# A change to a kernel

A Trainium2 kernel in raw Bass. Each change is traced through the code before it is run; then its result is given, and at the end why.

## The inputs

From the reference program:

~~~python
D_MODEL = 1024
BATCH = 1
SEQ = 1024
DEPTH = 1
DEC_BATCH = 8
DEC_SEQ = 8
PAST_LEN = 8192
PAGE_SIZE = 128
MIX_WIDTH = D_MODEL
C_CONV = MIX_WIDTH // 2
C_RWKV = MIX_WIDTH - C_CONV
HEAD_DIM = 64
N_HEADS = C_RWKV // HEAD_DIM
CONV_WIDTH = 31
D_DECAY_LORA = 64
D_AAA_LORA = 64
D_GATE_LORA = 128
D_SHIFT = 3 * C_RWKV + D_DECAY_LORA + D_AAA_LORA + D_GATE_LORA
D_IN = 2 * C_CONV + D_SHIFT
N_EXPERT_GROUPS = 4
EXPERTS_PER_GROUP = 8
TOP_K = 2
D_EXPERT = 256
RMS_EPS = 1e-6
LN_EPS = 1e-5
GN_EPS = 64e-5
RWKV_SPLITS = (C_RWKV, 2 * C_RWKV, 3 * C_RWKV, 3 * C_RWKV + D_DECAY_LORA,
               3 * C_RWKV + D_DECAY_LORA + D_AAA_LORA)
kernel_name = "hymba_conformer_rwkv7_hiermoe_step"
~~~

The reference program's inputs, by name, type and shape:

~~~text
x_prompt: float32 [1, 1024, 1024]
x_sample: float32 [8, 8, 1024]
state_conv: float32 [1, 8, 30, 512]
state_shift: float32 [1, 8, 1792]
state_wkv: float32 [1, 8, 8, 64, 64]
norm1_g: float32 [1, 1024]
w_in: float32 [1, 1024, 2816]
conv_w: float32 [1, 31, 512]
conv_b: float32 [1, 512]
conv_ln_g: float32 [1, 512]
conv_ln_b: float32 [1, 512]
mu_shift: float32 [1, 1792]
w0: float32 [1, 512]
w_decay_up: float32 [1, 64, 512]
a0: float32 [1, 512]
w_aaa_up: float32 [1, 64, 512]
w_gate_up: float32 [1, 128, 512]
k_k: float32 [1, 512]
k_a: float32 [1, 512]
r_k: float32 [1, 512]
gn_g: float32 [1, 512]
gn_b: float32 [1, 512]
w_out: float32 [1, 1024, 1024]
norm2_g: float32 [1, 1024]
w_router_group: float32 [1, 1024, 4]
b_router_group: float32 [1, 4]
w_router_expert: float32 [1, 1024, 32]
b_router_expert: float32 [1, 32]
w_exp_gate: float32 [1, 4, 8, 1024, 256]
w_exp_up: float32 [1, 4, 8, 1024, 256]
w_exp_down: float32 [1, 4, 8, 256, 1024]
norm_f_g: float32 [1024]
~~~

## The kernel

This version passes the check below. Parts that the changes do not touch are left out, as marked.

~~~python
from contextlib import ExitStack
import numpy as np
import concourse.bass as bass
from concourse import mybir
F32 = mybir.dt.float32
U32 = mybir.dt.uint32
ALU = mybir.AluOpType
ACT = mybir.ActivationFunctionType
AX = mybir.AxisListType
P = 128
D = 1024
DC = D // P
SEQ = 1024
SB, ST = 8, 8
NS = SB * ST
N = SEQ + NS
NT = SEQ // P + 1
C = 512
CT = C // P
HD = 64
W = 31
HB = W - 1
DS = 1792
ZT = DS // P
# ... lines 25 to 28 left out
TOPK = 2
# ... lines 30 to 38 left out
LV = 6
LV8 = 3
PR = {}
# ... lines 42 to 44 left out
NPR = sum(c for _, c in PR.values())
# ... lines 46 to 49 left out
def rows_of(i):
    return P if i < NT - 1 else NS
def hybrid_decoder_step(nc, x_prompt, x_sample, state_conv, state_shift, state_wkv, norm1_g, w_in, conv_w, conv_b,
# ... lines 53 to 57 left out
    with ctx:
        def sb(name, shape, dt=F32):
            return ctx.enter_context(nc.sbuf_tensor(name, shape, dt))
        def sem(name):
            return ctx.enter_context(nc.semaphore(name))
        xn2_rows = nc.dram_tensor("xn2_rows", (N, D), F32, kind="Internal").ap()
        y_rows = nc.dram_tensor("y_rows", (N * TOPK, D), F32, kind="Internal").ap()
        ident = sb("ident", [P, P])
        tri_cum = sb("tri_cum", [P, 2, 2, 64])
        tri_cum8 = sb("tri_cum8", [NS, 2, 64])
        mask_ar = sb("mask_ar", [P, 2, 64])
        mask_ar8 = sb("mask_ar8", [P, 2, 64])
        mask_lv = sb("mask_lv", [P, LV, 64])
        mask_lv0t = sb("mask_lv0t", [P, 64])
        seqmask = sb("seqmask", [P, SB, 64])
        rowmask = sb("rowmask", [P, SB])
# ... lines 74 to 78 left out
        before = sb("before", [P, P])
# ... lines 80 to 85 left out
        gain = sb("gain", [P, D])
# ... lines 87 to 89 left out
        stat = sb("stat", [P, 8, NT])
        ARENA = 46900
        arena = sb("arena", [P, ARENA])
        def at(off, *shape):
            n = int(np.prod(shape))
            assert off + n <= ARENA, (off, n)
            v = arena[:, off:off + n]
            if len(shape) > 1:
                names = "abcdef"[:len(shape)]
                v = v.rearrange(f"p ({' '.join(names)}) -> p {' '.join(names)}",
                                **{k: s for k, s in zip(names[1:], shape[1:])})
            return v
        O_ZS = 0
        O_XN = O_ZS + ZT * N
        O_R1 = O_XN + DC * N
        O_HX = O_R1
        O_WIN = O_HX + CT * HXW
        O_XR = O_WIN + 6 * DC * P
        O_CO = O_XR + 5 * D
        O_EX = O_CO + CT * N
# ... lines 110 to 117 left out
        O_LD = O_CO
        ld_prm = at(O_LD, P)
        ld_cw = at(O_LD + P, P)
        ld_shift = at(O_LD + 2 * P, DS)
        ld_conv = at(O_LD + 2 * P + DS, 2, C)
# ... lines 123 to 125 left out
        ps = ctx.enter_context(nc.psum_tensor("ps", [P, 8, 512], F32))
        sgw = at(O_WIN, NT, C)
        yT = at(O_WIN, NT, CT, P)
# ... lines 129 to 141 left out
        off = [O_HX]
        def take(*shape):
            v = at(off[0], *shape)
            off[0] += int(np.prod(shape))
            return v
        lwst = take(C)
        vst = take(CT, P)
        e_in = [take(CT, P), at(O_EX + CT * 64, CT, P)]
        e_ex, e_neg = take(CT, P), take(CT, P)
        AR = [take(CT, 2, P), at(O_EX + CT * 64 + CT * P, CT, 2, P)]
        bt, kt = take(CT, P), take(CT, P)
        btok = take(2, CT, 64)
        assert off[0] <= O_WIN
        off[0] = O_XR
        MM = take(2, CT, 64)
        ktok = take(2, CT, 64)
        vtok = take(2, CT, 64)
        GB = take(2, CT, 2, 64)
        GK = take(2, CT, 2, 64)
        RHS, UU = take(CT, 64), take(CT, 64)
        assert off[0] <= O_XR + 5 * D
        off[0] = O_WIN + NT * C
        X = take(2, CT, 64)
        XT = take(2, CT, P)
# ... lines 166 to 177 stand in the diff
        wout = at(O_XN, DC, D)
        xres = [at(O_HX + s * D, D) for s in range(3)]
        hres = at(O_ZS, NT, D)
        off[0] = O_ZS + NT * D
        xn2 = [take(D) for _ in range(2)]
        x2T = [take(DC, P) for _ in range(2)]
        squares2 = take(D)
        assert off[0] <= O_XN
# ... lines 186 to 193 left out
        off[0] = O_EX + 330
# ... lines 195 to 201 left out
        off[0] = O_CO
# ... lines 203 to 215 left out
        off[0] = O_RT + 224
# ... lines 217 to 230 left out
        assert O_XN + UN * WSZ <= O_CO
        off[0] = O_ZS + NT * D
        xgT = [take(DC, P) for _ in range(2)]
        ye = [take(D) for _ in range(2)]
        gs, gu = take(F), take(F)
        hT = take(2, P)
        assert off[0] <= O_XN
        off[0] = O_XN + UN * WSZ
# ... lines 239 to 247 stand in the diff
        pool_chain = sem("pool_chain")
        dve_chain = sem("dve_chain")
        tables_in = sem("tables_in")
        tables_psum = sem("tables_psum")
# ... lines 252 to 254 left out
        sq_done, ms_done, std_done, xn_done = sem("sq_done"), sem("ms_done"), sem("std_done"), sem("xn_done")
# ... lines 256 to 273 left out
        c_in, c_psum, e_done, prod_done = sem("c_in"), sem("c_psum"), sem("e_done"), sem("prod_done")
        prod2_done = sem("prod2_done")
        tok_psum, tok_act, tok_dve = sem("tok_psum"), sem("tok_act"), sem("tok_dve")
        gb_psum, gk_psum, gb_done, gk_done, pt_done = (sem(n) for n in ("gb_psum", "gk_psum", "gb_done", "gk_done",
                                                                        "pt_done"))
        x1t_done, m_psum, m_done, x_psum, x_done, xt_act = (sem(n) for n in (
            "x1t_done", "m_psum", "m_done", "x_psum", "x_done", "xt_act"))
        MC, MD, XC, TC = 2 * (LV + 1), 2 * LV + 1, 2 * (LV - 1), LV - 1
        rhs_psum, rhs_done, u_psum, u_done = (sem(n) for n in ("rhs_psum", "rhs_done", "u_psum", "u_done"))
        s_psum, s_sum, s_done, y_psum, y_done = (sem(n) for n in ("s_psum", "s_sum", "s_done", "y_psum", "y_done"))
# ... lines 284 to 290 left out
        fin_psum, fin_copied, fin_stored = sem("fin_psum"), sem("fin_copied"), sem("fin_stored")
        s_loaded, s8_psum, s8_in = sem("s_loaded"), sem("s8_psum"), sem("s8_in")
        a8_done, uv8_done, s8_done = sem("a8_done"), sem("uv8_done"), sem("s8_done")
# ... lines 294 to 299 left out
        tables2_in = sem("tables2_in")
# ... lines 301 to 315 left out
        xg_in = [sem(f"xg_in{s}") for s in range(UN)]
        ye_out = [sem(f"ye_out{s}") for s in range(2)]
# ... lines 318 to 324 stand in the diff
            last = engine.value_load(last_turn[0:1, 0:1], min_val=NE // UN - 1, max_val=NTILE_X // UN - 1)
            with engine.Fori(0, last) as t:
# ... lines 327 to 333 left out
        def _(sp):
            def load_x(i):
# ... lines 336 to 338 left out
                sp.dma_start(x_in[i % 3][0:rows_of(i), :], src).then_inc(x_loaded[i % 3], 16)
            load_x(0)
            sp.dma_start(gain[:, :], norm1_g[0, :].partition_broadcast(P)).then_inc(gain1_in, 16)
            load_x(1)
            load_x(2)
            for vec, name in ((mu_shift, "mu"), (k_k, "k_k"), (k_a, "k_a"), (r_k, "r_k"), (a0, "a0"), (gn_g, "gn_g"),
                              (gn_b, "gn_b"), (conv_b, "conv_b"), (conv_ln_g, "ln_g"), (conv_ln_b, "ln_b")):
                r0, n = PR[name]
                sp.dma_start(ld_prm[r0:r0 + n, :], vec[0, :].rearrange("(t p) -> t p", p=P)).then_inc(tables_in, 16)
            sp.dma_start(ld_cw[0:W * CT, :], conv_w[0].rearrange("k (c p) -> (k c) p", p=P)).then_inc(tables_in, 16)
            sp.dma_start(ld_shift[0:SB, :], state_shift[0]).then_inc(tables_in, 16)
            sc = state_conv[0].rearrange("(h b) k c -> h (b k) c", h=2)
            for h in range(2):
                sp.dma_start(ld_conv[0:4 * HB, h, :], sc[h]).then_inc(tables_in, 16)
            sp.dma_start(w0_all[:, :], w0[0, :].partition_broadcast(P)).then_inc(tables_in, 16)
            sp.dma_start(w_da[0:64, :], w_decay_up[0]).then_inc(tables_in, 16)
            sp.dma_start(w_da[64:128, :], w_aaa_up[0]).then_inc(tables_in, 16)
            sp.dma_start(w_g[:, :], w_gate_up[0]).then_inc(tables_in, 16)
# ... lines 357 to 367 left out
            sp.dma_start(new_conv_p[0, 0], conv_tail[0:HB, 0, :]).then_inc(tails_out, 16)
            for g, (b0, b1) in enumerate(TG):
# ... lines 370 to 401 stand in the diff
                if i >= 3:
                    sp.wait_ge(h_done, i - 2)
                src = x_prompt[0, i * P:(i + 1) * P, :] if i < NT - 1 else x_sample.rearrange("b t d -> (b t) d")
                sp.dma_start(xres[i % 3][0:r, :], src).then_inc(x_loaded[i % 3], 16)
                if i >= 2:
                    j = i - 2
                    sp.wait_ge(xn2_done, j + 1)
                    sp.dma_start(xn2_rows[j * P:j * P + rows_of(j), :], xn2[j % 2][0:rows_of(j), :])\
# ... lines 410 to 431 left out
            sp.dma_start(gain[:, :], norm_f_g.partition_broadcast(P)).then_inc(tables2_in, 16)
# ... lines 433 to 435 left out
            y_pairs = y_rows.rearrange("(n k) d -> n k d", k=TOPK)
            def result_out(i):
                r = rows_of(i)
                sp.wait_ge(fin_done, i + 1)
                dst = y_prompt[0, i * P:(i + 1) * P, :] if i < NT - 1 else y_sample.rearrange("b t d -> (b t) d")
# ... lines 441 to 452 stand in the diff
            sp.wait_ge(fin_stored, 32 * (CT + 1))
            sp.wait_ge(tails_out, 16 * (3 + SB))
        N_TABLES = 18
        @block.gpsimd
        def _(pool):
            step = [0]
            def link(ins):
                step[0] += 1
                ins.then_inc(pool_chain, 1)
                pool.wait_ge(pool_chain, step[0])
            def select(v, cmp, base, cm, pattern, fill=0.0):
                link(pool.affine_select(out=v, in_=v, compare_op=cmp, fill=fill, base=base, pattern=pattern,
# ... lines 465 to 470 stand in the diff
            for e in range(2):
                select(tri_cum[:, e, :, :], ALU.is_ge, 0, 1, [[-64, 2], [0, 64]])
# ... lines 473 to 475 left out
            for e in range(2):
                select(tri_cum8[:, e, :], ALU.is_ge, 0, 1, [[-ST, SB], [0, ST]])
# ... lines 478 to 519 left out
            pool.affine_select(out=before[:, :], in_=before[:, :], compare_op=ALU.is_ge, fill=0.0, base=-1,
                               pattern=[[1, P]], channel_multiplier=-1).then_inc(const_ready, 1)
            for j in range(ZT):
# ... lines 523 to 526 left out
                pool.tensor_copy(lastz[:, zt, 1:1 + SB], zbuf[j % 2][:, 1 + SEQ:].rearrange(
                    "p (b t) -> p b t", b=SB)[:, :, ST]).then_inc(last_done, 1)
# ... lines 529 to 606 left out
        def _(act):
            def square(i):
                r = rows_of(i)
                act.wait_ge(x_loaded[i % 3], 16 * (i // 3 + 1))
                act.activation(squares[0:r, :], x_in[i % 3][0:r, :], ACT.Square,
                               accum_out=stat[0:r, 0, i:i + 1]).then_inc(sq_done, 1)
# ... lines 613 to 709 left out
            def tok_copies(i, r):
                for j, (dst, b) in enumerate(((vtok, 0), (btok, 1), (ktok, 0))):
# ... lines 712 to 714 left out
                    act.activation(dst[64:128, 0, :, :], src[0:64, :, 64:128], ACT.Copy).then_inc(tok_act, 1)
# ... lines 716 to 719 left out
            def xt_copy(m):
# ... lines 721 to 723 left out
                act.activation(XT[64:128, 0, :, 64:128], src[:, :, 64:128], ACT.Copy).then_inc(xt_act, 1)
            def rhs_copy(n):
                act.wait_ge(rhs_psum, n + 1)
                act.activation(RHS, banks(2)[:, 0:CT * 64].rearrange("p (h n) -> p h n", h=CT), ACT.Copy)\
                    .then_inc(rhs_done, 1)
            def y_copy(i, n, c):
                act.wait_ge(y_psum, n + 1)
                act.activation(yT[:, bass.ds(i, 1), :, c * 64:c * 64 + 64].rearrange("p a h n -> p (a h) n"),
                               banks(4)[:, 0:CT * 64].rearrange("p (h n) -> p h n", h=CT), ACT.Copy)\
                    .then_inc(y_done, 1)
            act.wait_ge(co_done, CT)
            act.sem_inc(y_done, 1)
            def act_turn(i, q, next_r):
# ... lines 737 to 746 left out
                for c in range(2):
                    rhs_copy(2 * i + c)
                    y_copy(i, 2 * i + c, c)
# ... lines 750 to 778 stand in the diff
                    act.wait_ge(gvar_part, hp)
                for m, (y3, flat) in enumerate(pieces(yT, gn_sq, hp)):
                    ins = act.activation(flat, y3, ACT.Square)
                ins.then_inc(gsq_done, 1)
            act.wait_ge(gvar_done, 1)
            act.activation(gn_rstd[0:8, :], gn_rstd[0:8, :], ACT.Sqrt).then_inc(gstd_done, 1)
            def square2(i):
                r = rows_of(i)
                act.wait_ge(h_done, i + 1)
                act.activation(squares2[0:r, :], hres[0:r, i, :], ACT.Square, accum_out=stat[0:r, 4, i:i + 1])\
                    .then_inc(sq_done, 1)
                act.wait_ge(ms_done, NT + i + 1)
                act.activation(stat[0:r, 6, i:i + 1], stat[0:r, 5, i:i + 1], ACT.Sqrt).then_inc(std_done, 1)
            def copy_T2(i):
# ... lines 793 to 796 left out
                act.activation(x2T[i % 2][:, 0:4, 0:r], banks(4).rearrange("p (c n) -> p c n", c=4)[:, :, 0:r],
                               ACT.Copy).then_inc(xT_act, 1)
# ... lines 799 to 815 left out
            def act_step(turn, s, ahead):
# ... lines 817 to 823 left out
                act.activation(ye[s % 2][:, 0:512], banks(5), ACT.Copy).then_inc(ye_act, 1)
            copy_xg(0, 0)
            sigmoid(0, 0)
# ... lines 827 to 854 stand in the diff
                if i >= 2:
                    pe.wait_ge(xT_act, i - 1)
                    pe.wait_ge(xT_dve, i - 1)
                for c in range(DC):
# ... lines 859 to 864 stand in the diff
            for q in range(MT):
# ... lines 866 to 875 left out
                for n0 in range(0, N, 512):
                    n1 = min(n0 + 512, N)
                    for c in range(DC):
# ... lines 879 to 884 stand in the diff
                else:
                    pe.wait_ge(last_done, ZT)
                    pe.wait_ge(hx_ready, CT)
                for j, src in enumerate(srcs):
                    ins = pe.transpose(dst[0:src.shape[1], j * P:(j + 1) * P], src, ident[:, :])
# ... lines 890 to 929 left out
            pe.wait_ge(conv_tap, 2 * CT * W)
# ... lines 931 to 975 left out
            def pairs(dst, lhs, rhs):
                for hp in range(CT):
                    ins = pe.matmul(dst[:, hp * 64:hp * 64 + 64], lhs[:, hp, :], rhs[:, hp, :], start=True, stop=True)
                return ins
# ... lines 980 to 998 left out
            def invert(i, chunks, levels, meanwhile=None):
# ... lines 1000 to 1004 left out
                for k in range(1, levels):
# ... lines 1006 to 1017 left out
                    for c in range(chunks):
# ... lines 1019 to 1021 left out
                        elif c == 0:
                            pe.wait_ge(xt_act, TC * i + k - 1)
                        pairs(banks(6 + c)[:, 256:512], XT[:, c, :, :], MM[:, c, :, :]).then_inc(x_psum, 1)
# ... lines 1025 to 1036 left out
            def chain(i, q, c):
                n = 2 * i + c
                t0 = c * 64
                if c == 0:
                    pe.wait_ge(m_done, MD * i + MD)
                    pe.wait_ge(xt_act, TC * i + TC)
                    pe.wait_ge(tok_act, 3 * i + 3)
# ... lines 1044 to 1053 left out
                if c:
                    pe.wait_ge(y_done, n + 1)
# ... lines 1056 to 1060 left out
                pairs(banks(3), XT[:, c, :, :], RHS).then_inc(u_psum, 1)
                group(banks(5), [(lambda p, hp: ktok[p:p + 64, c, hp, :], lambda p, hp: vtok[p:p + 64, c, hp, :])],
                      last=False)
                pe.wait_ge(u_done, n + 1)
                group(banks(5), [(lambda p, hp: btok[p:p + 64, c, hp, :], lambda p, hp: UU[p:p + 64, hp, :])],
                      fresh=False).then_inc(s_psum, 1)
                group(banks(4), [(lambda p, hp: UU[p:p + 64, hp, :], lambda p, hp: GB[p:p + 64, c, hp, 1, :])],
                      fresh=False).then_inc(y_psum, 1)
# ... lines 1069 to 1077 left out
            pe.wait_ge(tok_act, 3 * (NT - 1))
            pe.wait_ge(tok_dve, 3 * (NT - 1))
# ... lines 1080 to 1138 stand in the diff
                    n1 = min(n0 + 512, N)
                    if src is not None:
                        rhs = src[:, n0:n1]
                    elif n1 < N:
                        rhs = yT[:, n0 // P:n1 // P, hp, :]
                    else:
                        rhs = yT[:, NT - 1, hp, 0:NS]
# ... lines 1146 to 1168 left out
            pe.wait_ge(tables2_in, 16 * 6)
            def project(i):
# ... lines 1171 to 1173 left out
                for half in range(2):
                    for c in range(2 * CT):
                        lhs = co[:, c, i * P:i * P + r] if c < CT else yT[:, i, c - CT, 0:r]
# ... lines 1177 to 1215 left out
            for k in range(TOPK):
                for i in range(NT):
# ... lines 1218 to 1220 left out
                    pe.matmul(banks(6)[:, 0:2 * NCOL], r_os[n % 2][0:r, :], r_ot[n % 2][0:r, :, :].rearrange(
                        "p a n -> p (a n)"), start=(n == 0), stop=(n == TOPK * NT - 1)).then_inc(onehot_used, 1)
# ... lines 1223 to 1261 left out
        def _(dve):
            step = [0]
            def link(ins):
                step[0] += 1
                ins.then_inc(dve_chain, 1)
# ... lines 1267 to 1276 stand in the diff
                dve.tensor_scalar(stat[0:r, 1, i:i + 1], stat[0:r, 0, i:i + 1], 1.0 / D, RMS_EPS, ALU.mult, ALU.add)\
                    .then_inc(ms_done, 1)
            def scale(i):
                r = rows_of(i)
                dve.wait_ge(std_done, i + 1)
                link(dve.reciprocal(stat[0:r, 3, i:i + 1], stat[0:r, 2, i:i + 1]))
# ... lines 1283 to 1296 left out
            for i in range(NT):
                if i + 1 < NT:
                    mean_square(i + 1)
# ... lines 1300 to 1306 stand in the diff
                    dve.tensor_copy(cw[:, :, :].rearrange("p k c -> p (k c)"), tb[:, 64:64 + W * CT])
                    dve.tensor_copy(shift0[:, :, :].rearrange("p t b -> p (t b)"), tb[:, 192:192 + ZT * SB])
                    for h in range(2):
                        for c in range(CT):
                            ins = dve.tensor_copy(
                                hx[:, c, HB + SEQ:].rearrange("p (b k) -> p b k", b=SB)[:, 4 * h:4 * h + 4, 0:HB],
                                banks(4 + h)[:, c * 4 * HB:(c + 1) * 4 * HB].rearrange("p (b k) -> p b k", b=4))
                    link(ins)
# ... lines 1315 to 1320 stand in the diff
                for _ in range(n):
                    if done[0] == len(taps):
# ... lines 1323 to 1460 left out
            def u_copy(n):
                dve.wait_ge(u_psum, n + 1)
                dve.tensor_copy(UU, banks(3)[:, 0:CT * 64].rearrange("p (h n) -> p h n", h=CT)).then_inc(u_done, 1)
            def new_state(n, q, c):
                dve.wait_ge(s_psum, n + 1)
# ... lines 1466 to 1471 left out
            def dve_turn(i, q, next_r):
# ... lines 1473 to 1486 left out
                for c in range(2):
                    u_copy(2 * i + c)
                    new_state(2 * i + c, q, c)
            scaled_a(0, 0, P)
# ... lines 1491 to 1521 stand in the diff
                    ins = dve.tensor_tensor(y3, y3, mean, ALU.subtract)
                ins.then_inc(gdev_done, 1)
# ... lines 1524 to 1561 left out
            def norm2(i):
                r = rows_of(i)
                dve.wait_ge(sq_done, NT + i + 1)
                dve.tensor_scalar(stat[0:r, 5, i:i + 1], stat[0:r, 4, i:i + 1], 1.0 / D, RMS_EPS, ALU.mult, ALU.add)\
                    .then_inc(ms_done, 1)
                dve.wait_ge(std_done, NT + i + 1)
                link(dve.reciprocal(stat[0:r, 6, i:i + 1], stat[0:r, 6, i:i + 1]))
                if i == 0:
                    dve.wait_ge(tables2_in, 16 * 6)
# ... lines 1571 to 1644 left out
            flat = "p k i e -> p (k i) e"
# ... lines 1646 to 1694 left out
            dve.wait_ge(onehot_used, TOPK * NT)
# ... lines 1696 to 1721 left out
            copy_xg(0, 0)
# ... lines 1723 to 1750 stand in the diff
        'b_router_expert', 'w_exp_gate', 'w_exp_up', 'w_exp_down', 'norm_f_g']
_OUTS = [((1, SEQ, D), 'float32'), ((SB, ST, D), 'float32'), ((1, 1, HB, C), 'float32'), ((1, 1, DS), 'float32'),
         ((1, 1, 2 * CT, HD, HD), 'float32'), ((1, SB, HB, C), 'float32'), ((1, SB, DS), 'float32'),
         ((1, SB, 2 * CT, HD, HD), 'float32')]
def kernel(**inputs):
# ... lines 1756 to 1761 left out
    for name in _INS:
        a = _np.ascontiguousarray(inputs[name])
        arrays[f"in_{name}_dram"] = a
        args.append(nc.dram_tensor(f"in_{name}_dram", a.shape, _mybir.dt.from_np(a.dtype), kind="ExternalInput").ap())
    for i, (shape, dtype) in enumerate(_OUTS):
        dt = _mybir.dt.from_np(_np.dtype(dtype))
        args.append(nc.dram_tensor(f"out_{i}_dram", shape, dt, kind="ExternalOutput").ap())
# ... lines 1769 to 1771 left out
~~~

## The check

Each version is built for the chip and then run in the instruction-level simulator with its race detector on. The run must end, and the outputs must be finite and agree with the reference within bounds. A version can fail by a data race, a semaphore race, a deadlock, NaN or inf, wrong values, a read of memory that it has not written, or a refusal by the build. The simulator fills memory that was never written with NaN and refuses most reads of bytes that still belong to an earlier tile.

## Change 1, to the kernel above

~~~diff
--- before.py
+++ after.py
@@ -166,12 +166,16 @@
         PT = at(O_ZS + WA0 * N, 2, CT, P)
         assert off[0] <= O_XR
         ST0 = at(O_EX, CT, 64)
-        S8 = at(O_EX + CT * 64, SB, 64)
-        s_stage = at(O_EX + CT * 64 + SB * 64, SB * P)
-        s_raw = gain[0:64, :].rearrange("v (b n) -> v b n", b=SB)
-        A8 = GB[:, 1, :, :, :].rearrange("p h e n -> p (h e n)").rearrange("p (b n) -> p b n", b=SB)
-        U8 = GK[:, 1, :, :, :].rearrange("p h e n -> p (h e n)").rearrange("p (b n) -> p b n", b=SB)
-        V8 = PT[:, 1, :, :].rearrange("p h n -> p (h n)").rearrange("p (b n) -> p b n", b=SB)
+        s_raw = [at(O_XN + hp * SB * P, SB, P)[0:64, :, :] for hp in range(CT)]
+        off[0] = O_XN + CT * SB * P
+        S8 = [take(SB, 64) for _ in range(CT)]
+        A8 = [take(SB, 64) for _ in range(CT)]
+        V8 = [take(SB, 64)]
+        assert off[0] <= O_R1
+        V8.append(PT[:, 1, :, :].rearrange("p h n -> p (h n)").rearrange("p (b n) -> p b n", b=SB))
+        U8 = [G[:, 1, :, :, :].rearrange("p h e n -> p (h e n)").rearrange("p (b n) -> p b n", b=SB) for G in (GB, GK)]
+        s_stage = at(O_EX + CT * 64 + CT * P, CT * P)
+        S_IN, S_NEW, S_OUT = (7, 3, 5, 7), (5, 6, 7, 5), (0, 2, 0, 2)
         gn_sq = at(O_HX, N)
         gn_bonus = at(O_HX + N, N)
         gn_rstd = at(O_HX + 2 * N, N)
@@ -239,9 +243,10 @@
         xg = [take(D) for _ in range(UN)]
         g_idx = [sb(f"g_idx{s}", [P, 1], U32) for s in range(UN)]
         s_idx = [sb(f"s_idx{s}", [P, 1], U32) for s in range(2)]
-        yk = [at(O_XN + s * 2 * D, TOPK, D) for s in range(2)]
-        fin = [at(O_XN + 4 * D + s * D, D) for s in range(2)]
-        fin_sq = at(O_XN + 6 * D, D)
+        YS = 3
+        yk = [at(O_XN + s * 2 * D, TOPK, D) for s in range(YS)]
+        fin = [at(O_XN + (2 * YS + s) * D, D) for s in range(2)]
+        fin_sq = [at(O_XN + (2 * YS + 2 + s) * D, D) for s in range(2)]
         def banks(b, n=1):
             return ps[:, b:b + n, :].rearrange("p b n -> p (b n)")
         const_ready = sem("const_ready")
@@ -318,7 +323,7 @@
         gu_psum, gs_done, gmul_done, hx_done, ht_psum, ht_done = (sem(n) for n in (
             "gu_psum", "gs_done", "gmul_done", "hx_done", "ht_psum", "ht_done"))
         yd_psum, ye_act, ye_dve = sem("yd_psum"), sem("ye_act"), sem("ye_dve")
-        yk_in = [sem(f"yk_in{s}") for s in range(2)]
+        yk_in = [sem(f"yk_in{s}") for s in range(YS)]
         ff_done, fin_done = sem("ff_done"), sem("fin_done")
         fin_out = [sem(f"fin_out{s}") for s in range(2)]
         def expert_turns(engine, step):
@@ -370,32 +375,28 @@
                 for b in range(b0, b1):
                     r0 = (b - b0) * SK + ST
                     sp.dma_start(new_conv_s[0, b], conv_tail[r0:r0 + HB, 1 + g, :]).then_inc(tails_out, 16)
-            def load_states(hp):
+            sp.wait_ge(prod_done, NT)
+            for hp in range(CT):
                 for p in range(2):
-                    sp.dma_start(s_raw[:, :, p * 64:p * 64 + 64], state_wkv[0, :, 2 * hp + p].rearrange(
+                    sp.dma_start(s_raw[hp][:, :, p * 64:p * 64 + 64], state_wkv[0, :, 2 * hp + p].rearrange(
                         "b v k -> v b k")).then_inc(s_loaded, 16)
-            load_states(0)
-            for hp in range(-1, CT):
+            sp.wait_ge(fin_copied, 1)
+            for p in range(2):
+                sp.dma_start(new_wkv_p[0, 0].rearrange("(h p) v k -> p v h k", p=2)[p],
+                             s_stage[0:64, :].rearrange("v (h p k) -> v h p k", h=CT, p=2)[:, :, p, :])\
+                    .then_inc(fin_stored, 16)
+            for hp in range(CT):
                 sp.wait_ge(fin_copied, hp + 2)
                 for p in range(2):
-                    if hp < 0:
-                        sp.dma_start(new_wkv_p[0, 0].rearrange("(h p) v k -> p v h k", p=2)[p],
-                                     s_stage[0:64, 0:CT * P].rearrange("v (h p k) -> v h p k", h=CT, p=2)[:, :, p, :])\
-                            .then_inc(fin_stored, 16)
-                    else:
-                        sp.dma_start(new_wkv_s[0, :, 2 * hp + p].rearrange("b v k -> v b k"),
-                                     s_stage[0:64, :].rearrange("v (b p k) -> v b p k", b=SB, p=2)[:, :, p, :])\
-                            .then_inc(fin_stored, 16)
-                if 0 <= hp < CT - 1:
-                    load_states(hp + 1)
-            sp.wait_ge(prod_done, NT)
-            sp.dma_start(wout, w_out[0].rearrange("(c p) n -> p c n", p=P)).then_inc(tables2_in, 16)
-            sp.wait_ge(s8_psum, CT)
+                    sp.dma_start(new_wkv_s[0, :, 2 * hp + p].rearrange("b v k -> v b k"),
+                                 s_raw[hp][:, :, p * 64:p * 64 + 64]).then_inc(fin_stored, 16)
             sp.dma_start(gain[:, :], norm2_g[0, :].partition_broadcast(P)).then_inc(tables2_in, 16)
             sp.dma_start(w_rt[:, :, 0:NG], w_router_group[0].rearrange("(p c) n -> p c n", c=DC)).then_inc(tables2_in, 16)
             sp.dma_start(w_rt[:, :, NG:], w_router_expert[0].rearrange("(p c) n -> p c n", c=DC)).then_inc(tables2_in, 16)
             sp.dma_start(b_rt[:, 0:NG], b_router_group[0, :].partition_broadcast(P)).then_inc(tables2_in, 16)
             sp.dma_start(b_rt[:, NG:], b_router_expert[0, :].partition_broadcast(P)).then_inc(tables2_in, 16)
+            sp.wait_ge(fin_stored, 32 * (CT + 1))
+            sp.dma_start(wout, w_out[0].rearrange("(c p) n -> p c n", p=P)).then_inc(tables2_in, 16)
             sp.wait_ge(mix_done, CT)
             for i in range(NT):
                 r = rows_of(i)
@@ -441,12 +442,12 @@
                 sp.dma_start(dst, fin[i % 2][0:r, :]).then_inc(fin_out[i % 2], 16)
             for i in range(NT):
                 r = rows_of(i)
-                if i >= 2:
-                    sp.wait_ge(ff_done, i - 1)
-                sp.dma_start(yk[i % 2][0:r, :, :], y_pairs[i * P:i * P + r, :, :]).then_inc(yk_in[i % 2], 16)
-                if i >= 2:
-                    result_out(i - 2)
-            for i in range(NT - 2, NT):
+                if i >= YS:
+                    sp.wait_ge(ff_done, i - YS + 1)
+                sp.dma_start(yk[i % YS][0:r, :, :], y_pairs[i * P:i * P + r, :, :]).then_inc(yk_in[i % YS], 16)
+                if i >= YS:
+                    result_out(i - YS)
+            for i in range(NT - YS, NT):
                 result_out(i)
             sp.wait_ge(fin_out[0], 16 * ((NT + 1) // 2))
             sp.wait_ge(fin_out[1], 16 * (NT // 2))
@@ -465,6 +466,7 @@
                                         channel_multiplier=cm))
             link(pool.memset(ident[:, :], 0.0))
             select(ident[:, :], ALU.not_equal, 0, 1, [[-1, P]], 1.0)
+            pool.sem_inc(const_ready, 1)
             link(pool.memset(tri_cum[:, :, :, :], LOGW))
             select(tri_cum[:, 0, :, :], ALU.is_ge, 0, -1, [[64, 2], [1, 64]])
             select(tri_cum[:, 1, :, :], ALU.is_ge, -1, -1, [[64, 2], [1, 64]])
@@ -750,29 +752,25 @@
             for part in range(3):
                 exps(0, 0, P, part)
             rwkv_turns(act, act_turn)
-            def final_copy(n, width):
-                act.wait_ge(fin_psum, n + 1)
-                if n:
-                    act.wait_ge(fin_stored, 32 * n)
-                act.activation(s_stage[0:64, 0:width], banks(0, 2)[0:64, 0:width], ACT.Copy).then_inc(fin_copied, 1)
-            final_copy(0, CT * P)
+            act.wait_ge(fin_psum, 1)
+            act.activation(s_stage[0:64, :], banks(0)[0:64, :], ACT.Copy).then_inc(fin_copied, 1)
             i8, n8 = NT - 1, 2 * (NT - 1)
+            for hp in range(CT):
+                act.wait_ge(s8_psum, hp + 1)
+                act.activation(S8[hp], banks(S_IN[hp]).rearrange("p (b n) -> p b n", b=SB), ACT.Copy)\
+                    .then_inc(s8_in, 1)
             tok_copies(i8, NS)
             for k in range(1, LV8 + 1):
                 if k >= 2:
                     xt_copy(MC * i8 + k)
                 if k < LV8:
                     x_copy(XC * i8 + k - 1, 0)
-            for hp in range(CT):
-                act.wait_ge(s8_psum, hp + 1)
-                if hp:
-                    act.wait_ge(fin_psum, hp + 1)
-                act.activation(S8, banks(7).rearrange("p (b n) -> p b n", b=SB), ACT.Copy).then_inc(s8_in, 1)
-                act.wait_ge(rhs_psum, n8 + hp + 1)
-                act.activation(RHS[:, hp, :], banks(2)[:, 0:64], ACT.Copy).then_inc(rhs_done, 1)
-                act.wait_ge(y_psum, n8 + hp + 1)
-                act.activation(yT[:, i8, hp, 0:64], banks(4)[:, 0:64], ACT.Copy).then_inc(y_done, 1)
-                final_copy(hp + 1, SB * P)
+            rhs_copy(n8)
+            y_copy(i8, n8, 0)
+            for hp in range(CT):
+                act.wait_ge(fin_psum, hp + 2)
+                act.activation(s_raw[hp], banks(S_OUT[hp], 2)[0:64, :].rearrange("v (b n) -> v b n", b=SB), ACT.Copy)\
+                    .then_inc(fin_copied, 1)
             for hp in range(CT):
                 act.wait_ge(gdev_done, hp + 1)
                 if hp:
@@ -827,28 +825,32 @@
             copy_xg(1, 1)
             last_act = expert_turns(act, act_step)
             act.wait_ge(yd_psum, last_act * UN + UN)
-            for i in range(NT):
-                r = rows_of(i)
-                act.wait_ge(ff_done, i + 1)
-                act.activation(fin_sq[0:r, :], hres[0:r, i, :], ACT.Square, accum_out=stat[0:r, 0, i:i + 1])\
-                    .then_inc(sq_done, 1)
-                act.wait_ge(ms_done, 2 * NT + i + 1)
-                act.activation(stat[0:r, 2, i:i + 1], stat[0:r, 1, i:i + 1], ACT.Sqrt).then_inc(std_done, 1)
+            for i in range(NT + 1):
+                if i < NT:
+                    r = rows_of(i)
+                    act.wait_ge(ff_done, i + 1)
+                    act.activation(fin_sq[i % 2][0:r, :], hres[0:r, i, :], ACT.Square, accum_out=stat[0:r, 0, i:i + 1])\
+                        .then_inc(sq_done, 1)
+                if i >= 1:
+                    r = rows_of(i - 1)
+                    act.wait_ge(ms_done, 2 * NT + i)
+                    act.activation(stat[0:r, 2, i - 1:i], stat[0:r, 1, i - 1:i], ACT.Sqrt).then_inc(std_done, 1)
         @block.tensor
         def _(pe):
             pe.wait_ge(const_ready, 1)
-            pe.wait_ge(tables_in, 16 * N_TABLES)
-            tb = banks(6)
-            pe.transpose(tb[:, 0:NPR], ld_prm[0:NPR, :], ident[0:NPR, 0:NPR])
-            pe.transpose(tb[:, 64:64 + W * CT], ld_cw[0:W * CT, :], ident[0:W * CT, 0:W * CT])
-            for t in range(ZT):
-                pe.transpose(tb[:, 192 + SB * t:192 + SB * (t + 1)], ld_shift[0:SB, t * P:(t + 1) * P],
-                             ident[0:SB, 0:SB])
-            for h in range(2):
-                for c in range(CT):
-                    ins = pe.transpose(banks(4 + h)[:, c * 4 * HB:(c + 1) * 4 * HB],
-                                       ld_conv[0:4 * HB, h, c * P:(c + 1) * P], ident[0:4 * HB, 0:4 * HB])
-            ins.then_inc(tables_psum, 1)
+            def tables():
+                pe.wait_ge(tables_in, 16 * N_TABLES)
+                tb = banks(6)
+                pe.transpose(tb[:, 0:NPR], ld_prm[0:NPR, :], ident[0:NPR, 0:NPR])
+                pe.transpose(tb[:, 64:64 + W * CT], ld_cw[0:W * CT, :], ident[0:W * CT, 0:W * CT])
+                for t in range(ZT):
+                    pe.transpose(tb[:, 192 + SB * t:192 + SB * (t + 1)], ld_shift[0:SB, t * P:(t + 1) * P],
+                                 ident[0:SB, 0:SB])
+                for h in range(2):
+                    for c in range(CT):
+                        ins = pe.transpose(banks(4 + h)[:, c * 4 * HB:(c + 1) * 4 * HB],
+                                           ld_conv[0:4 * HB, h, c * P:(c + 1) * P], ident[0:4 * HB, 0:4 * HB])
+                ins.then_inc(tables_psum, 1)
             for i in range(NT):
                 r = rows_of(i)
                 pe.wait_ge(xn_done, i + 1)
@@ -859,6 +861,8 @@
                     ins = pe.transpose(banks(2 * (i % 2) + c // 4)[:, (c % 4) * P:(c % 4) * P + r],
                                        xn[i % 2][0:r, c * P:(c + 1) * P], ident[0:r, 0:r])
                 ins.then_inc(xT_psum, 1)
+                if i == 3:
+                    tables()
             pe.wait_ge(xT_act, NT)
             pe.wait_ge(xT_dve, NT)
             pe.wait_ge(tables_done, 1)
@@ -879,6 +883,7 @@
                         ins = pe.matmul(pr[:, n0:n1], win[q % 6][:, c, :], xnT[:, c, n0:n1],
                                         start=(c == 0), stop=(c == DC - 1))
                 ins.then_inc(proj_done, 1)
+            pe.wait_ge(const_ready, 2)
             def tail(step, dst, srcs):
                 if step:
                     pe.wait_ge(tail_copied, step)
@@ -1080,59 +1085,74 @@
             for hp in range(CT):
                 ins = pe.transpose(banks(0)[0:64, hp * P:(hp + 1) * P], ST0[:, hp, :], ident[:, :])
             ins.then_inc(fin_psum, 1)
+            pe.wait_ge(s_loaded, 32 * CT)
+            for hp in range(CT):
+                if hp == 3:
+                    pe.wait_ge(s8_in, 1)
+                for b in range(SB):
+                    ins = pe.transpose(banks(S_IN[hp])[:, b * 64:b * 64 + 64], s_raw[hp][:, b, :], ident[0:64, 0:64])
+                ins.then_inc(s8_psum, 1)
             pe.wait_ge(fin_copied, 1)
             i8, n8 = NT - 1, 2 * (NT - 1)
             prepare(i8, 0, NS, 1)
             invert(i8, 1, LV8)
-            pe.wait_ge(xt_act, TC * i8 + LV8 - 1)
             pe.wait_ge(tok_act, 3 * i8 + 3)
             pe.wait_ge(gb_done, n8 + 1)
             pe.wait_ge(gk_done, n8 + 1)
-            for hp in range(CT):
-                pe.wait_ge(s_loaded, 32 * (hp + 1))
-                if hp:
-                    pe.wait_ge(s8_in, hp)
-                for b in range(SB):
-                    ins = pe.transpose(banks(7)[:, b * 64:b * 64 + 64], s_raw[:, b, :], ident[0:64, 0:64])
-                ins.then_inc(s8_psum, 1)
-                pe.wait_ge(s8_in, hp + 1)
-                pe.wait_ge(a8_done, hp + 1)
-                if hp:
-                    pe.wait_ge(rhs_done, n8 + hp)
+            pe.wait_ge(s8_in, CT)
+            pe.wait_ge(a8_done, CT)
+            for hp in range(CT):
                 for b in range(-1, SB):
                     for p in (0, 64):
-                        lhs = GK[p:p + 64, 0, hp, 0, :] if b < 0 else A8[p:p + 64, b, :]
-                        rhs = vtok[p:p + 64, 0, hp, :] if b < 0 else S8[p:p + 64, b, :]
-                        ins = pe.matmul(banks(2)[p:p + 64, 0:64], lhs, rhs, start=(b < 0), stop=(b == SB - 1))
-                ins.then_inc(rhs_psum, 1)
-                pe.wait_ge(rhs_done, n8 + hp + 1)
-                pe.matmul(banks(3)[:, 0:64], XT[:, 0, hp, :], RHS[:, hp, :], start=True, stop=True)\
-                    .then_inc(u_psum, 1)
-                pe.wait_ge(u_done, n8 + hp + 1)
+                        lhs = GK[p:p + 64, 0, hp, 0, :] if b < 0 else A8[hp][p:p + 64, b, :]
+                        rhs = vtok[p:p + 64, 0, hp, :] if b < 0 else S8[hp][p:p + 64, b, :]
+                        ins = pe.matmul(banks(2)[p:p + 64, hp * 64:hp * 64 + 64], lhs, rhs, start=(b < 0),
+                                        stop=(b == SB - 1))
+            ins.then_inc(rhs_psum, 1)
+            pe.wait_ge(xt_act, TC * i8 + LV8 - 1)
+            for hp in range(CT):
                 for p in (0, 64):
-                    pe.matmul(banks(4)[p:p + 64, 0:64], UU[p:p + 64, hp, :], GB[p:p + 64, 0, hp, 1, :],
-                              start=True, stop=False, skip_group_check=True)
-                    pe.matmul(banks(4)[p:p + 64, 0:64], vtok[p:p + 64, 0, hp, :], GK[p:p + 64, 0, hp, 1, :],
-                              start=False, stop=False, skip_group_check=True)
+                    y = banks(4)[p:p + 64, hp * 64:hp * 64 + 64]
+                    pe.matmul(y, vtok[p:p + 64, 0, hp, :], GK[p:p + 64, 0, hp, 1, :], start=(hp == 0), stop=False,
+                              skip_group_check=True)
                     for b in range(SB):
-                        ins = pe.matmul(banks(4)[p:p + 64, b * ST:(b + 1) * ST], S8[p:p + 64, b, :],
-                                        AR[0][p:p + 64, hp, 1, b * ST:(b + 1) * ST], start=False, stop=(b == SB - 1),
-                                        skip_group_check=True)
-                ins.then_inc(y_psum, 1)
+                        pe.matmul(y[:, b * ST:(b + 1) * ST], S8[hp][p:p + 64, b, :],
+                                  AR[0][p:p + 64, hp, 1, b * ST:(b + 1) * ST], start=False, stop=False,
+                                  skip_group_check=True)
+            pe.wait_ge(rhs_done, n8 + 1)
+            pairs(banks(3), XT[:, 0, :, :], RHS).then_inc(u_psum, 1)
+            pe.wait_ge(u_done, n8 + 1)
+            for hp in range(CT):
+                for p in (0, 64):
+                    ins = pe.matmul(banks(4)[p:p + 64, hp * 64:hp * 64 + 64], UU[p:p + 64, hp, :],
+                                    GB[p:p + 64, 0, hp, 1, :], start=False, stop=(hp == CT - 1),
+                                    skip_group_check=True)
+            ins.then_inc(y_psum, 1)
+            def new_states(hp):
                 pe.wait_ge(uv8_done, hp + 1)
+                if hp == 3:
+                    pe.wait_ge(s8_done, 1)
                 for p in (0, 64):
-                    pe.matmul(banks(5)[p:p + 64, :], btok[p:p + 64, 0, hp, :],
-                              U8[p:p + 64, :, :].rearrange("p b n -> p (b n)"), start=True, stop=False)
-                    ins = pe.matmul(banks(5)[p:p + 64, :], ktok[p:p + 64, 0, hp, :],
-                                    V8[p:p + 64, :, :].rearrange("p b n -> p (b n)"), start=False, stop=True)
+                    pe.matmul(banks(S_NEW[hp])[p:p + 64, :], btok[p:p + 64, 0, hp, :],
+                              U8[hp % 2][p:p + 64, :, :].rearrange("p b n -> p (b n)"), start=True, stop=False)
+                    ins = pe.matmul(banks(S_NEW[hp])[p:p + 64, :], ktok[p:p + 64, 0, hp, :],
+                                    V8[hp % 2][p:p + 64, :, :].rearrange("p b n -> p (b n)"), start=False, stop=True)
                 ins.then_inc(s_psum, 1)
+            def states_back(hp):
                 pe.wait_ge(s8_done, hp + 1)
-                pe.wait_ge(fin_copied, hp + 1)
+                if hp >= 2:
+                    pe.wait_ge(fin_copied, hp)
                 for b in range(SB):
-                    ins = pe.transpose(banks(b // 4)[0:64, b % 4 * P:(b % 4 + 1) * P], S8[:, b, :], ident[:, :])
+                    ins = pe.transpose(banks(S_OUT[hp] + b // 4)[0:64, b % 4 * P:(b % 4 + 1) * P], S8[hp][:, b, :],
+                                       ident[:, :])
                 ins.then_inc(fin_psum, 1)
+            for hp in range(CT):
+                new_states(hp)
+                if hp:
+                    states_back(hp - 1)
+            states_back(CT - 1)
             pe.wait_ge(fin_copied, CT + 1)
-            pe.wait_ge(y_done, 2 * (NT - 1) + CT + 1)
+            pe.wait_ge(y_done, 2 * (NT - 1) + 2)
             pe.wait_ge(s8_done, CT)
             def over_tokens(dst, lhs, hp, src=None, **flags):
                 for n0 in range(0, N, 512):
@@ -1267,10 +1287,6 @@
                 dve.wait_ge(dve_chain, step[0])
             dve.memset(stat[:, 7, :], 0.0)
             dve.memset(hx[:, :, 0:HB], 0.0)
-            dve.wait_ge(const_ready, 1)
-            for m in (mask_ar, mask_ar8, mask_lv, mask_lv0t, rowmask):
-                flat = m[:, :] if len(m.shape) == 2 else m[:, :, :].rearrange("p a b -> p (a b)")
-                dve.tensor_copy(flat[64:128, :], flat[0:64, :])
             def mean_square(i):
                 r = rows_of(i)
                 dve.wait_ge(sq_done, i + 1)
@@ -1300,7 +1316,7 @@
                 scale(i)
                 if i >= 1:
                     copy_T(i - 1)
-                if i == 1:
+                if i == 5:
                     dve.wait_ge(tables_psum, 1)
                     tb = banks(6)
                     dve.tensor_copy(prm[:, :], tb[:, 0:NPR])
@@ -1315,6 +1331,10 @@
                     dve.tensor_scalar(om_ka[:, :], prm[:, PR["k_a"][0]:PR["k_a"][0] + CT], -1.0, 1.0,
                                       ALU.mult, ALU.add).then_inc(tables_done, 1)
             copy_T(NT - 1)
+            dve.wait_ge(const_ready, 2)
+            for m in (mask_ar, mask_ar8, mask_lv, mask_lv0t, rowmask):
+                flat = m[:, :] if len(m.shape) == 2 else m[:, :, :].rearrange("p a b -> p (a b)")
+                dve.tensor_copy(flat[64:128, :], flat[0:64, :])
             taps = [(c, k) for c in range(CT) for k in range(W)]
             done = [0]
             def conv(n):
@@ -1491,31 +1511,34 @@
             scaled_b(0, P)
             rwkv_turns(dve, dve_turn)
             i8, n8 = NT - 1, 2 * (NT - 1)
+            for hp in range(CT):
+                dve.tensor_tensor(A8[hp], AR[0][:, hp, 0, 0:64].unsqueeze(1).broadcast_to([P, SB, 64]),
+                                  seqmask[:, :, :], ALU.mult).then_inc(a8_done, 1)
             masked(n8, 0, 2, GB, gb_psum, gb_done, mask_ar8)
             plus_identity(n8, 0)
             masked(n8, 0, 4, GK, gk_psum, gk_done, mask_ar8)
             for k in range(LV8):
                 level_mask(MC * i8 + k, k, 0)
-            for hp in range(CT):
-                if hp:
-                    dve.wait_ge(y_psum, n8 + hp)
-                dve.tensor_tensor(A8, AR[0][:, hp, 0, 0:64].unsqueeze(1).broadcast_to([P, SB, 64]), seqmask[:, :, :],
-                                  ALU.mult).then_inc(a8_done, 1)
-                dve.wait_ge(u_psum, n8 + hp + 1)
-                dve.tensor_copy(UU[:, hp, :], banks(3)[:, 0:64]).then_inc(u_done, 1)
-                dve.wait_ge(u_done, n8 + hp + 1)
-                if hp:
-                    dve.wait_ge(s_psum, n8 + hp)
-                else:
-                    dve.wait_ge(tok_act, 3 * NT)
+            u_copy(n8)
+            dve.wait_ge(u_done, n8 + 1)
+            dve.wait_ge(tok_act, 3 * NT)
+            def u_v_rows(hp):
+                if hp >= 2:
+                    dve.wait_ge(s_psum, n8 + hp - 1)
                 rows = rowmask[:, :].unsqueeze(2).broadcast_to([P, SB, 64])
-                dve.tensor_tensor(U8, UU[:, hp, :].unsqueeze(1).broadcast_to([P, SB, 64]), rows, ALU.mult)
-                dve.tensor_tensor(V8, vtok[:, 0, hp, :].unsqueeze(1).broadcast_to([P, SB, 64]), rows, ALU.mult)\
+                dve.tensor_tensor(U8[hp % 2], UU[:, hp, :].unsqueeze(1).broadcast_to([P, SB, 64]), rows, ALU.mult)
+                dve.tensor_tensor(V8[hp % 2], vtok[:, 0, hp, :].unsqueeze(1).broadcast_to([P, SB, 64]), rows, ALU.mult)\
                     .then_inc(uv8_done, 1)
+            def sample_state(hp):
                 dve.wait_ge(s_psum, n8 + hp + 1)
-                link(dve.tensor_tensor(S8, banks(5).rearrange("p (b n) -> p b n", b=SB), S8, ALU.add))
-                dve.tensor_tensor(S8, S8, e_in[0][:, hp, 0:64].rearrange("p (b t) -> p b t", b=SB)[:, :, ST - 1]
+                link(dve.tensor_tensor(S8[hp], banks(S_NEW[hp]).rearrange("p (b n) -> p b n", b=SB), S8[hp], ALU.add))
+                dve.tensor_tensor(S8[hp], S8[hp], e_in[0][:, hp, 0:64].rearrange("p (b t) -> p b t", b=SB)[:, :, ST - 1]
                                   .unsqueeze(2).broadcast_to([P, SB, 64]), ALU.mult).then_inc(s8_done, 1)
+            u_v_rows(0)
+            for hp in range(CT):
+                if hp + 1 < CT:
+                    u_v_rows(hp + 1)
+                sample_state(hp)
             for hp in range(CT):
                 dve.wait_ge(gmean_psum, hp + 1)
                 for y3, mean in pieces(yT, banks(0, 3)[:, 0:N], hp):
@@ -1723,28 +1746,39 @@
             hidden(0, 0)
             copy_xg(1, 1)
             expert_turns(dve, dve_step)
-            for i in range(NT):
-                r = rows_of(i)
-                dve.wait_ge(yk_in[i % 2], 16 * (i // 2 + 1))
+            def combine(i):
+                r = rows_of(i)
+                dve.wait_ge(yk_in[i % YS], 16 * (i // YS + 1))
                 for k in range(TOPK):
-                    ins = dve.scalar_tensor_tensor(out=hres[0:r, i, :], in0=yk[i % 2][0:r, k, :],
+                    ins = dve.scalar_tensor_tensor(out=hres[0:r, i, :], in0=yk[i % YS][0:r, k, :],
                                                    scalar=w_k[0:r, k, i:i + 1], in1=hres[0:r, i, :], op0=ALU.mult,
                                                    op1=ALU.add)
                     if k == 0:
                         link(ins)
                 ins.then_inc(ff_done, 1)
-                dve.wait_ge(ff_done, i + 1)
+            def last_mean_square(i):
+                r = rows_of(i)
                 dve.wait_ge(sq_done, 2 * NT + i + 1)
                 dve.tensor_scalar(stat[0:r, 1, i:i + 1], stat[0:r, 0, i:i + 1], 1.0 / D, RMS_EPS, ALU.mult, ALU.add)\
                     .then_inc(ms_done, 1)
+            def last_scale(i):
+                r = rows_of(i)
                 dve.wait_ge(std_done, 2 * NT + i + 1)
                 link(dve.reciprocal(stat[0:r, 3, i:i + 1], stat[0:r, 2, i:i + 1]))
                 if i == 0:
                     dve.wait_ge(tables2_in, 16 * 7)
                 if i >= 2:
                     dve.wait_ge(fin_out[i % 2], 16 * (i // 2))
+                dve.wait_ge(ff_done, i + 1)
                 dve.scalar_tensor_tensor(out=fin[i % 2][0:r, :], in0=hres[0:r, i, :], scalar=stat[0:r, 3, i:i + 1],
                                          in1=gain[0:r, :], op0=ALU.mult, op1=ALU.mult).then_inc(fin_done, 1)
+            for i in range(NT + 2):
+                if i < NT:
+                    combine(i)
+                if 1 <= i <= NT:
+                    last_mean_square(i - 1)
+                if i >= 2:
+                    last_scale(i - 2)
 _INS = ['x_prompt', 'x_sample', 'state_conv', 'state_shift', 'state_wkv', 'norm1_g', 'w_in', 'conv_w', 'conv_b',
         'conv_ln_g', 'conv_ln_b', 'mu_shift', 'w0', 'w_decay_up', 'a0', 'w_aaa_up', 'w_gate_up', 'k_k', 'k_a', 'r_k',
         'gn_g', 'gn_b', 'w_out', 'norm2_g', 'w_router_group', 'b_router_group', 'w_router_expert',
~~~

### Trace

1. Hunks in order.
 - Layout: `s_raw`, `S8`, `A8` and `V8[0]` move to `O_XN`; `s_stage` shrinks; `S_IN`, `S_NEW`, `S_OUT` name banks.
 - Final buffers: three `yk`, two `fin`, two `fin_sq`; `yk_in` becomes three semaphores.
 - SP: all states load after `prod_done`; stores come from `s_raw`; `wout` loads last; the result loop uses depth 3.
 - Pool: an extra `const_ready` increment after `ident`.
 - ACT: four `S8` copies, one `rhs_copy`, one `y_copy`, four copies back; the final loop is skewed by one.
 - PE: `tables()` at `i == 3`; `const_ready` 2 before `tail`; the sample chunk is batched.
 - DVE: mask copies later, tables at `i == 5`, A8 first, split `u_v_rows`/`sample_state`, final loop skewed by two.

2. Space. N = 1088, so the XN region is 8*1088 = 8704 floats. `s_raw` takes 4*1024 = 4096, `S8` 2048 (6144), `A8` 2048 (8192), `V8[0]` 512, giving 8704. `assert off[0] <= O_R1` holds with equality. `s_stage` occupies O_EX+768 to O_EX+1280, a subset of its old range. `PT` is defined before `V8.append`. Later `take` runs reset `off[0]`.

3. `const_ready`. `select(ident...)` is linked, so its completion has been waited for before `pool.sem_inc`. PE at 1 reads only `ident`. The second increment rides on the last `affine_select`, after linked work. Can value 1 be met by the wrong increment? Both come from Pool, the second being issued behind the first. DVE waits for 2 before copying masks, and Pool's constant work shows no wait on DVE. Whether a hidden line waits for 1 and wants more cannot be seen.

4. Tables. At i=3 PE writes banks 4, 5 and 6 while the x transposes use 0 to 3. PE i=4 needs `xT_dve` 3, which DVE supplies from `copy_T(2)` at its i=3, before its wait at i=5. `tables_psum` depends on SP loads queued early. `pe.wait_ge(tables_done, 1)` still precedes the projections. No cycle.

5. State loads. SP waits `prod_done` NT and then writes `s_raw`, floats 0..4096 of XN. The earlier kernel used the same wait before `wout` over 0..8192. PE waits `s_loaded` 32*4 = 128, the full total of eight DMAs, so partial completions cannot satisfy it. Could `prod_done` NT need PE's `prepare(i8)`? The incrementing lines are hidden; the chunk's `e_in`, `AR` are made ahead through `next_r`, so a cycle is not shown.

6. A8 is written by DVE immediately after `rwkv_turns`, with no printed `prod_done` wait. Who still reads XN there? The users are in omitted lines. `A8` reads `AR[0]` of the last chunk, so DVE is already past its own preparation of that chunk. Nothing printed shows another engine still reading; this remains the softest place. `S8` is safe: ACT waits `s8_psum`, PE `s_loaded`, SP `prod_done`. `V8[0]` comes after `u_done` 17, whose chain includes the same loads.

7. Incoming banks. hp 0,1,2,3 use 7,3,5,7. The repeat of 7 waits `s8_in` 1. Bank 3's last reader was covered by `u_done` 16 in `chain`; bank 7's by `m_done` and `xt_act`, since ACT's x copies precede its last xt copy. Bank 5 is read by `new_state(15)`; the `ST0` transposes need that result, though the wait sits in omitted lines. `prepare(i8,0,NS,1)` and inversion with one chunk concern banks 2, 4, 6 and the token banks 0, 1, after `fin_copied` 1. ACT drains all `S8` copies before `tok_copies`, and PE has issued every state transpose before prepare: no deadlock.

8. RHS. n8 = 16. PE waits `gb_done` 17, so bank 2 is drained, and `s8_in` 4, `a8_done` 4. For hp=0, p=0 the b=-1 matmul starts and b=0..7 accumulate into columns 0:64; hp=3 uses 192:256. Does hp=1's start spoil hp=0? The Trainium skill's PSUM page says it clears bits, not data; hp=0 is already complete. The two p halves are in different quadrants. One `rhs_psum` gives 17, which `rhs_copy(16)` waits for.

9. Output y in bank 4. Only hp=0 has `start=True`, in each half. It clears bits for the whole bank there, and hp=0 sets only columns 0:64. At hp=1, columns 64:128 are clear, so the vtok product overwrites and sets; the eight S8 products and later UU product add. hp=3 behaves likewise. `gk_done` 17 has released the old contents. `rhs_done` 17, `u_psum` 17, `u_done` 17, `y_psum` 17 each match a single increment. `y_done` is 1+16+1 = 18 = 2*8+2.

10. New states. DVE issues rows 0 and 1, then state 0, rows 2, state 1, rows 3, states 2 and 3. Rows 2 reuse slot 0 after `s_psum` 17; rows 3 after 18. PE issues new 0, new 1, back 0, new 2, back 1, new 3, back 2, back 3. New 1 needs `uv8_done` 2, available before DVE waits for `s_psum` 17. New banks are 5, 6, 7, 5; the last waits `s8_done` 1, after DVE read bank 5. Bank 6 has been drained by DVE's level masks and ACT's x copies, both before the chain to `uv8_done` 1.

11. Copies back. hp 0 uses banks 0-1, hp 1 banks 2-3 (RHS and U read already, through `rhs_done`, `u_done`), hp 2 waits `fin_copied` 2, meaning hp 0 was copied, hp 3 waits 3. b=5 lands in the second bank at column 128, or 5*128 in the flattened view, matching the ACT rearrange. ACT overwrites `s_raw[hp]` long after PE's reads. SP stores at `fin_copied` hp+2; `fin_stored` reaches 32*5 = 160 before `wout` overwrites the area, and all S8 readers precede `fin_copied` 5. The six `tables2_in` loads keep their total of 96. The gain load no longer meets raw states.

12. Final loop. `yk` spans 0..6D, `fin` 6D..8D, `fin_sq` 8D..10D from O_XN, 10240 floats, ending before `O_CO`. SP i=3 waits `ff_done` 1 and refills slot 0, then sends result 0. DVE: combine 0; combine 1, ms 0; combine 2, ms 1, scale 0; combine 3; and so on. Combine 4 needs SP past result 0, requiring `fin_done` 1, given at DVE i=2. Scale 2 at i=4 needs `fin_out[0]` 16, whose DMA is already issued. Tail: results 6, 7, 8 follow scales 6, 7, 8.

13. ACT in that loop squares i on `ff_done` i+1, then takes root i-1 on `ms_done` 18+i. DVE's ms(i-1) needs only `sq_done` 18+i. Scale(i-2) at DVE i needs root i-2, made at ACT i-1 before square i. `fin_sq` reuse at i=2 follows ACT's wait on `ms_done` for i=0. The counts close.

14. Weighing. No printed line yields a fault. The riskiest access is DVE's early `A8` write into XN, whose previous users are hidden; its source `AR[0]` places it after last-chunk preparation, and PE's use is closed by `pe.wait_ge(a8_done, CT)`. Next is the bank 5 reuse, closed by `pe.wait_ge(s8_done, 1)`. The forecast is a pass, with a race on XN as the main alternative.

Verdict before the run: it passes the check (chance of passing: 79 in 100).

### Result

The version passed the check.

## Why change 1 passed

A near version failed with a data race:

~~~text
PsumBankConflict: PSUM bank conflict (core 0): PE WRITE(ps) and the earlier Activation READ(ps) both use PSUM bank 4, partitions 0-31, and nothing orders them: the earlier instruction is Activation instruction #406 and engine PE is only synchronized with Activation instructions through #404.
Prior Instruction I-1656 : ACT Activation out=[dt.float32@arena_set+3036152:[[46900, 64], [128, 4], [1, 64]]] in=[dt.float32@ps_set+2112:[[4096, 64], [128, 4], [1, 64]], 0, 1, 0] func=ActivationFunctionType.Copy  update:S[xt_act]++1
[cut]
~~~

From that version to this one:

~~~diff
--- before.py
+++ after.py
@@ -1110,4 +1110,5 @@
                                         stop=(b == SB - 1))
             ins.then_inc(rhs_psum, 1)
+            pe.wait_ge(xt_act, TC * i8 + LV8 - 1)
             for hp in range(CT):
                 for p in (0, 64):
@@ -1119,5 +1120,4 @@
                                   AR[0][p:p + 64, hp, 1, b * ST:(b + 1) * ST], start=False, stop=False,
                                   skip_group_check=True)
-            pe.wait_ge(xt_act, TC * i8 + LV8 - 1)
             pe.wait_ge(rhs_done, n8 + 1)
             pairs(banks(3), XT[:, 0, :, :], RHS).then_inc(u_psum, 1)
~~~

The tight place is PSUM bank 4. In the last chunk ACT's `xt_copy` reads it, and PE then starts `y = banks(4)[p:p + 64, hp * 64:hp * 64 + 64]` before any `rhs_done` or `u_done` wait. `gk_done` orders only DVE's masked read of bank 4. What keeps it right is `pe.wait_ge(xt_act, TC * i8 + LV8 - 1)`, placed after `rhs_psum` and before the first y matmul: 5 * 8 + 3 - 1 = 42, which counts both last-chunk copies (k = 2 and 3).

The near version had that wait after the vtok and `S8` matmuls. Its message names a PE write against ACT instruction #406, an `xt_act` copy reading `ps_set+2112`. That is 4 * 512 + 64, bank 4 from column 64, and PE was synchronized only through #404. The PE instruction is not printed; likely it is the first y matmul. `rhs_done` would have covered the copy, since `rhs_copy(n8)` follows it on ACT, but PE waits for that only later.

The kernel before the change put the same wait ahead of the whole hp loop. The rule is from the message and the PSUM page: two engines on one bank and quadrant must be ordered, whatever the columns. The passing run is the simulator's; a chip run is not run.

The trace in hindsight. The outcome was right, but the trace closed bank 4 by the wrong wait. Step 9 is false: "`gk_done` 17 has released the old contents". That covers DVE's masked read; ACT's last `xt_copy` also reads bank 4, and only the `xt_act` wait for 42 orders it. The trace never cites that line, and step 14 ranks other places as riskiest. Steps 5, 6 and 7 rest partly on left-out lines. Step 6 left open the previous users of XN under `A8`; step 14's `pe.wait_ge(a8_done, CT)` orders PE's read, not DVE's write. The pass shows no race there in the simulator. The remaining counts checked, such as 128, 18 and 160, hold.

To carry over. When matmuls are moved ahead of a wait to overlap work, list every engine that still reads the destination bank, not just the one whose semaphore is waited for, and find a wait before the first write for each.
